# Per-token norm statistics of the first RMS norm taken from the transposed input tiles instead of a second load of x, with a scratch tile resized

A Trainium2 kernel in Tile, reviewed for correctness before it was run.

## The reference

~~~python
import jax, jax.numpy as jnp
from jax import lax
import numpy as np
D_MODEL = 2048
BATCH = 1
SEQ = 512
DEPTH = 1
N_META = 16
CONV_DIM = D_MODEL // 2
CONV_GROUPS = 16
CONV_K = 3
ATTN_HEADS = 16
HEAD_DIM = (D_MODEL - CONV_DIM) // ATTN_HEADS
ATTN_DIM = ATTN_HEADS * HEAD_DIM
PROJ_DIM = 3 * CONV_DIM + 3 * ATTN_DIM
D_FF = 4 * D_MODEL
GRID_W = 64
WIN_ROWS = 8
WIN_COLS = 16
COL_BLOCK = WIN_COLS
KEY_COL_BLOCK = 2 * WIN_COLS
RMS_EPS = 1e-6
NEG_INF = -1e30
kernel_name = "hybrid_shortconv_natten2d_block"
def rms_norm(x, g):
    xf = x.astype(jnp.float32)
    y = xf * lax.rsqrt(jnp.mean(xf * xf, axis=-1, keepdims=True) + RMS_EPS)
    return (y * g.astype(jnp.float32)).astype(x.dtype)
def short_conv_mixer(b_gate, c_gate, u, conv_w, conv_b):
    v = c_gate * u
    kern = conv_w.astype(v.dtype)[:, None, :]
    y = lax.conv_general_dilated(
        v, kern, window_strides=(1,), padding=[(CONV_K // 2, CONV_K // 2)],
        dimension_numbers=("NWC", "WIO", "NWC"), feature_group_count=v.shape[-1])
    return b_gate * (y + conv_b.astype(v.dtype))
def neighbourhood_attention(q, k, v, rpb):
    B, L, H, dh = q.shape
    S = L - N_META
    rows = S // GRID_W
    kh = min(WIN_ROWS, rows)
    nqb = GRID_W // COL_BLOCK
    scale = dh ** -0.5
    qm, km, vm = q[:, :N_META], k[:, :N_META], v[:, :N_META]
    qg = q[:, N_META:].reshape(B, rows, nqb, COL_BLOCK, H, dh)
    kg = k[:, N_META:].reshape(B, rows, GRID_W, H, dh)
    vg = v[:, N_META:].reshape(B, rows, GRID_W, H, dh)
    r = np.arange(rows)
    row_start = np.clip(r - kh // 2, 0, rows - kh)
    row_idx = row_start[:, None] + np.arange(kh)
    jb = np.arange(nqb)
    blk_start = np.clip(jb * COL_BLOCK - WIN_COLS // 2, 0, GRID_W - KEY_COL_BLOCK)
    col_idx = blk_start[:, None] + np.arange(KEY_COL_BLOCK)
    qc = jb[:, None] * COL_BLOCK + np.arange(COL_BLOCK)
    c0 = np.clip(qc - WIN_COLS // 2, 0, GRID_W - WIN_COLS)
    col_valid = (col_idx[:, None, :] >= c0[:, :, None]) & (col_idx[:, None, :] < c0[:, :, None] + WIN_COLS)
    dr_idx = row_idx - r[:, None] + (WIN_ROWS - 1)
    dc_idx = np.clip(col_idx[:, None, :] - qc[:, :, None] + (WIN_COLS - 1), 0, 2 * WIN_COLS - 2)
    gr = row_idx[:, :, None, None]
    gc = col_idx[None, None, :, :]
    k_win = kg[:, gr, gc]
    v_win = vg[:, gr, gc]
    bias = rpb[:, dr_idx[:, None, None, :, None], dc_idx[None, :, :, None, :]].astype(jnp.float32)
    bias = jnp.where(col_valid[None, None, :, :, None, :], bias, NEG_INF)
    s_win = jnp.einsum('brjihd,brkjmhd->bhrjikm', qg, k_win,
                       preferred_element_type=jnp.float32) * scale + bias[None]
    s_meta = jnp.einsum('brjihd,bnhd->bhrjin', qg, km,
                        preferred_element_type=jnp.float32) * scale
    n_win = kh * KEY_COL_BLOCK
    s = jnp.concatenate([s_meta, s_win.reshape(B, H, rows, nqb, COL_BLOCK, n_win)], axis=-1)
    p = jax.nn.softmax(s, axis=-1).astype(v.dtype)
    p_meta = p[..., :N_META]
    p_win = p[..., N_META:].reshape(B, H, rows, nqb, COL_BLOCK, kh, KEY_COL_BLOCK)
    o_real = (jnp.einsum('bhrjikm,brkjmhd->brjihd', p_win, v_win)
              + jnp.einsum('bhrjin,bnhd->brjihd', p_meta, vm)).reshape(B, S, H, dh)
    s_mm = jnp.einsum('bnhd,bmhd->bhnm', qm, km, preferred_element_type=jnp.float32) * scale
    p_mm = jax.nn.softmax(s_mm, axis=-1).astype(v.dtype)
    o_meta = jnp.einsum('bhnm,bmhd->bnhd', p_mm, vm)
    return jnp.concatenate([o_meta, o_real], axis=1).reshape(B, L, H * dh)
def setup_inputs(seed: int = 0) -> dict:
    key = jax.random.key(seed)
    ks = jax.random.split(key, 16)
    f32 = jnp.float32
    n = lambda k, shape, s: jax.random.normal(k, shape, f32) * s
    return {
        "x": n(ks[0], (BATCH, SEQ, D_MODEL), 1.0),
        "meta_tokens": n(ks[1], (N_META, D_MODEL), 1.0),
        "norm1_g": 1.0 + n(ks[2], (DEPTH, D_MODEL), 0.01),
        "w_in": n(ks[3], (DEPTH, D_MODEL, PROJ_DIM), D_MODEL ** -0.5),
        "conv_w": n(ks[4], (DEPTH, CONV_K, CONV_DIM), CONV_K ** -0.5),
        "conv_b": n(ks[5], (DEPTH, CONV_DIM), 0.01),
        "conv_norm_g": 1.0 + n(ks[6], (DEPTH, CONV_DIM), 0.01),
        "attn_rpb": n(ks[7], (DEPTH, ATTN_HEADS, 2 * WIN_ROWS - 1, 2 * WIN_COLS - 1), 0.02),
        "attn_norm_g": 1.0 + n(ks[8], (DEPTH, ATTN_DIM), 0.01),
        "w_out": n(ks[9], (DEPTH, D_MODEL, D_MODEL), D_MODEL ** -0.5),
        "norm2_g": 1.0 + n(ks[10], (DEPTH, D_MODEL), 0.01),
        "w_up": n(ks[11], (DEPTH, D_MODEL, D_FF), D_MODEL ** -0.5),
        "w_down": n(ks[12], (DEPTH, D_FF, D_MODEL), D_FF ** -0.5),
        "final_norm_g": 1.0 + n(ks[13], (D_MODEL,), 0.01),
    }
def reference(x, meta_tokens, norm1_g, w_in, conv_w, conv_b, conv_norm_g, attn_rpb,
              attn_norm_g, w_out, norm2_g, w_up, w_down, final_norm_g):
    B = x.shape[0]
    meta = jnp.broadcast_to(meta_tokens[None].astype(x.dtype), (B, N_META, D_MODEL))
    h_res = jnp.concatenate([meta, x], axis=1)
    L = h_res.shape[1]
    splits = [CONV_DIM, 2 * CONV_DIM, 3 * CONV_DIM,
              3 * CONV_DIM + ATTN_DIM, 3 * CONV_DIM + 2 * ATTN_DIM]
    for l in range(DEPTH):
        h = rms_norm(h_res, norm1_g[l])
        proj = h @ w_in[l].astype(h.dtype)
        b_gate, c_gate, u, q, k, v = jnp.split(proj, splits, axis=-1)
        y_conv = short_conv_mixer(b_gate, c_gate, u, conv_w[l], conv_b[l])
        y_attn = neighbourhood_attention(
            q.reshape(B, L, ATTN_HEADS, HEAD_DIM), k.reshape(B, L, ATTN_HEADS, HEAD_DIM),
            v.reshape(B, L, ATTN_HEADS, HEAD_DIM), attn_rpb[l])
        mix = jnp.concatenate([rms_norm(y_conv, conv_norm_g[l]),
                               rms_norm(y_attn, attn_norm_g[l])], axis=-1)
        h_res = h_res + mix @ w_out[l].astype(mix.dtype)
        h = rms_norm(h_res, norm2_g[l])
        h_res = h_res + jnp.square(jax.nn.relu(h @ w_up[l].astype(h.dtype))) @ w_down[l].astype(h.dtype)
    out = rms_norm(h_res, final_norm_g)
    return out[:, N_META:]
_first_inputs = setup_inputs
def setup_inputs(seed=0):
    import zlib
    import numpy as np
    out = dict(_first_inputs(seed))
    spreads = {}
    factors = {'norm1_g': 4.232,
     'conv_b': 64.0,
     'conv_norm_g': 54.336,
     'attn_rpb': 16.473,
     'attn_norm_g': 59.149,
     'norm2_g': 37.662,
     'final_norm_g': 30.874}
    for name, (base, spread) in spreads.items():
        noise = np.random.default_rng([zlib.crc32(name.encode()), seed]).standard_normal(out[name].shape)
        drawn = base * np.exp(spread * noise) if base else spread * noise
        out[name] = __import__('jax').numpy.asarray(drawn.astype(out[name].dtype))
    for name, factor in factors.items():
        out[name] = (out[name] * factor).astype(out[name].dtype)
    return out
_narrow_inputs = setup_inputs
def setup_inputs(seed=0):
    out = dict(_narrow_inputs(seed))
    wider = {'conv_norm_g': 7.91, 'attn_norm_g': 7.92, 'norm2_g': 5.56, 'final_norm_g': 6.25}
    for name, times in wider.items():
        mean = out[name].mean()
        out[name] = (mean + times * (out[name] - mean)).astype(out[name].dtype)
    return out
_drawn_inputs = setup_inputs
def setup_inputs(seed=0):
    import zlib
    import numpy as np
    out = dict(_drawn_inputs(seed))
    spreads = {}
    factors = {}
    for name, (base, spread) in spreads.items():
        noise = np.random.default_rng([zlib.crc32(name.encode()), seed]).standard_normal(out[name].shape)
        drawn = base * np.exp(spread * noise) if base else spread * noise
        out[name] = __import__('jax').numpy.asarray(drawn.astype(out[name].dtype))
    for name, factor in factors.items():
        out[name] = (out[name] * factor).astype(out[name].dtype)
    return out
~~~

## The kernel before

This version passed the check below.

~~~python
from contextlib import ExitStack, nullcontext
import concourse.bass as bass
import concourse.tile as tile
from concourse import mybir
from concourse.masks import make_identity
from concourse._compat import with_exitstack
F32 = mybir.dt.float32
F32R = mybir.dt.float32r
AF = mybir.ActivationFunctionType
ALU = mybir.AluOpType
P = 128
D = 2048
KT = D // P
SEQ = 512
NM = 16
L = NM + SEQ
NT = SEQ // P
CD = 1024
NPAIR = 8
DH = 64
GR, GC = 8, 64
DFF = 8192
FCH = 8
NCHUNK = DFF // (FCH * P)
EPS = 1e-6
SLAB = 1024
WARM = (10, 12)
MCOL = 256
BCOL = (0, 128, 272, 400)
KEYS = (0, 64, 192, 256)
KW = 272
HOLE = 3 * KW
SCOL = (0, KW, 2 * KW, 3 * KW + 64)
SW = 4 * KW + 64
NORM = (
    (0, 0, KW, 0),
    (1, KW, 64, HOLE),
    (1, KW + 64, KW - 64, KW + 64),
    (2, 2 * KW, KW, 2 * KW),
    (3, SCOL[3], KW, SCOL[3]),
)
SMETA = (256, 464, 608, 880)
BIAS = (
    (0, 0, 32, 16, 0),
    (272, 0, 24, 8, 1),
    (480, 24, 8, 32, 1),
    (544, 0, 8, 8, 1),
    (624, 8, 24, 16, 1),
    (896, 0, 32, 0, 2),
)
PT = ((1, 0, 3, 0), (2, 1, 3, 640), (0, 0, 2, 384), (3, 2, 2, 1024))
PTB = ((128, 0, 624, 1024), (336, 896, 480, 752))
PTC = (
    (0, 0, 4, (0, P), 0, 384),
    (1, 0, 2, (0, P), 128, 768),
    (1, 256, 2, (0, DH), 640, 384),
    (1, 256, 2, (DH, P), 256, 256),
)
def free_ap(base, dims):
    return bass.AP(tensor=base.tensor, offset=base.offset, ap=[base.ap[0], *dims])
class Ring:
    def __init__(self, *parts):
        self.slots = [(pool, bufs) for pool, bufs, n in parts for _ in range(n)]
        self.at = -1
    def next(self):
        self.at += 1
        return self.slots[self.at % len(self.slots)]
@with_exitstack
def hybrid_block_kernel(
    ctx: ExitStack,
    tc: tile.TileContext,
    x: bass.AP,
    xT: tuple,
    meta: bass.AP,
    norm1_g: bass.AP,
    w_in: bass.AP,
    conv_w: bass.AP,
    conv_b: bass.AP,
    conv_g: bass.AP,
    rpb: bass.AP,
    attn_g: bass.AP,
    w_out: bass.AP,
    norm2_g: bass.AP,
    w_up: bass.AP,
    w_down: bass.AP,
    final_g: bass.AP,
    mask: bass.AP,
    out: bass.AP,
):
    nc = tc.nc
    const = ctx.enter_context(tc.tile_pool(name="const", bufs=1, side="left"))
    wp = ctx.enter_context(tc.tile_pool(name="wp", bufs=1, side="left"))
    psum = ctx.enter_context(tc.tile_pool(name="psum", bufs=4, space=bass.MemoryType.PSUM))
    def bank(tag, name):
        return psum.tile([P, 512], F32, tag=tag, name=name)
    ident = const.tile([P, P], F32, name="ident")
    make_identity(nc, ident)
    mhalf = const.tile([P, NM], F32, name="mhalf")
    nc.vector.memset(mhalf, -0.5)
    par = const.tile([P, 64], F32, name="par")
    pm = const.tile([P, NT, 2, NM], F32, name="pm")
    cw, cb, cg, ag = par[:, 0:24].rearrange("p (t f) -> p t f", f=8), par[:, 24:32], par[:, 32:40], par[:, 40:48]
    g2T = par[:, 48:64]
    msk = const.tile([P, 3, 32], F32, name="msk")
    sqa = const.tile([P, SEQ], F32, name="sqa")
    rs_bc = const.tile([P, L], F32, name="rs_bc")
    x_v = x.rearrange("(r j i) d -> j i r d", j=NT, i=16)
    out_v = out.rearrange("(r j i) d -> j i r d", j=NT, i=16)
    def rstd(dst, ss, n, width):
        nc.gpsimd.tensor_scalar(dst, ss, 1.0 / n, EPS, op0=ALU.mult, op1=ALU.add)
        nc.gpsimd.tensor_tensor(dst, dst, mhalf[: dst.shape[0], :width], op=ALU.pow)
    wring = {}
    def load(src, name):
        pool, bufs = wring["raw"].next()
        raw = pool.tile([P, SLAB], F32, tag="raw", name=f"raw_{name}", bufs=bufs)
        nc.sync.dma_start(raw, src)
        return raw
    def part_tiles(name):
        pool, bufs = wring["split"].next()
        return [pool.tile([P, SLAB], F32R, tag=t, name=f"{t}_{name}", bufs=bufs) for t in ("whi", "wlo")]
    def parts(raw, b, name):
        hi, lo = part_tiles(name)
        split(hi, lo, raw)
        return (
            hi.rearrange("p (a b) -> p a b", b=b),
            lo.rearrange("p (a b) -> p a b", b=b),
        )
    def slab(src, b, name):
        return parts(load(src, name), b, name)
    def split(hi, lo, src, scale=None):
        if scale is None:
            nc.scalar.copy(hi, src)
            nc.vector.tensor_tensor(lo, src, hi.bitcast(F32), op=ALU.subtract)
        else:
            nc.scalar.activation(hi, src, AF.Copy, scale=scale)
            nc.vector.scalar_tensor_tensor(
                lo, src, scale, hi.bitcast(F32), op0=ALU.mult, op1=ALU.subtract
            )
    hTp = tc.alloc_tile_pool(name="hTp", bufs=1, side="right")
    h_hi = hTp.tile([P, KT, L], F32R, name="h_hi")
    h_lo = hTp.tile([P, KT, L], F32R, name="h_lo")
    cv = tc.alloc_tile_pool(name="cv", bufs=1, side="right")
    BBLK, CBLK, UBLK, QBLK, KBLK, VBLK = range(0, 48, 8)
    PER = SLAB // P
    ALL = [(272, lambda t, kt: t[:, kt, 0:272]), (256, lambda t, kt: t[:, kt, 272:528])]
    CONV = [(258, lambda t, kt: t[:, kt, 0:258]), (256, lambda t, kt: t[:, kt, 272:528])]
    REAL = [(512, lambda t, kt: free_ap(t[:, kt, 0:528], [[272, 2], [1, 256]]))]
    def project_kt(banks, sel, w, kt):
        wh, wl = w[0][:, kt % PER, :], w[1][:, kt % PER, :]
        for b, (_, cols) in zip(banks, sel):
            nc.tensor.matmul(b, lhsT=wh, rhs=cols(h_hi, kt), start=kt == 0, stop=False)
            nc.tensor.matmul(b, lhsT=wh, rhs=cols(h_lo, kt), start=False, stop=False)
        for b, (_, cols) in zip(banks, sel):
            nc.tensor.matmul(b, lhsT=wl, rhs=cols(h_hi, kt), start=False, stop=kt == KT - 1)
    def out_banks(sel, name, tag="mm"):
        return [bank(tag, f"mm_{name}_{i}")[:, :n] for i, (n, _) in enumerate(sel)]
    def project(blk, sel, name, tag="mm"):
        banks = out_banks(sel, name, tag)
        for s0 in range(0, KT, PER):
            w = slab(w_in[blk, s0 // PER], P, f"{name}_{s0}")
            for kt in range(s0, s0 + PER):
                project_kt(banks, sel, w, kt)
        return banks
    rs_real = free_ap(rs_bc, [[272, 2], [1, 256]])
    with tc.tile_pool(name="p0", bufs=1, side="left") as p0:
        wring["raw"] = Ring((wp, 3, 3))
        wring["split"] = Ring((wp, 3, 2), (p0, 2, 2))
        warm = p0.tile([P, 1], F32, name="warm")
        nc.scalar.activation(warm, mhalf[:, 0:1], AF.Square)
        ones = p0.tile([P, P], F32, name="ones")
        nc.vector.memset(ones, 1.0)
        pg = bank("aux", "pg")
        for _ in range(WARM[0]):
            nc.tensor.transpose(pg[:, P : 2 * P], in_=ident, identity=ident)
        g1r = p0.tile([KT, P], F32, name="g1r")
        g1T = p0.tile([P, KT], F32, name="g1T")
        mt = p0.tile([P, 256], F32, name="mt")
        junk = p0.tile([P, D // 2], mybir.dt.bfloat16, name="junk")
        meta_v = meta.rearrange("t (c f) -> (t c) f", f=256)
        nc.sync.dma_start(g1r, norm1_g.rearrange("(k p) -> k p", p=P))
        xTs, raws = [[], []], [[], []]
        for q in range(4):
            xTs[0].append(p0.tile([P, 4 * KW], F32, tag="xs", name=f"xT0_{q}", bufs=8))
        for a in range(2):
            for r, nm in zip(raws, "kv"):
                r.append(p0.tile([P, SLAB], F32, tag="raw", name=f"raw_{nm}0_{a}", bufs=4))
        half = [slice(i * SLAB // 2, (i + 1) * SLAB // 2) for i in range(2)]
        for q in range(4):
            a, cs = q // 2, half[q % 2]
            nc.sync.dma_start(xTs[0][q], xT[0][q])
            for r, blk in zip(raws, (KBLK, VBLK)):
                nc.sync.dma_start(r[a][:, cs], w_in[blk, a, :, cs])
        for q in range(4):
            xTs[1].append(p0.tile([P, 4 * KW], F32, tag="xs", name=f"xT1_{q}", bufs=8)[:, : 4 * 256])
            nc.sync.dma_start(xTs[1][q], xT[1][q])
        nc.sync.dma_start(mt[0:8], meta_v[120:128])
        nc.sync.dma_start(mt[8:128], meta_v[0:120])
        xt, q_raw = [], []
        for t in range(NT):
            xt.append([])
            for i in range(2):
                xt[t].append(p0.tile([P, 4 * KW], F32, tag="xs", name=f"xt{t}_{i}", bufs=8)[:, 0 : D // 2])
                x_last = nc.sync.dma_start(xt[t][i], x_v[t][:, :, i * D // 2 : (i + 1) * D // 2])
            if t == 1:
                q_raw += [load(w_in[QBLK, a], f"q0_{a}") for a in range(2)]
        rows = p0.tile([64, P], F32, name="rows")
        nc.sync.dma_start(rows[0:24], conv_w.rearrange("t (f p) -> (t f) p", p=P))
        for i, v in enumerate((conv_b, conv_g, attn_g)):
            nc.sync.dma_start(rows[24 + 8 * i : 32 + 8 * i], v.rearrange("(f p) -> f p", p=P))
        nc.sync.dma_start(rows[48:64], norm2_g.rearrange("(f p) -> f p", p=P))
        nc.tensor.transpose(pg[:, 0:KT], in_=g1r, identity=ident[0:KT, 0:KT])
        nc.vector.tensor_copy(g1T, pg[:, 0:KT])
        for _ in range(WARM[1]):
            nc.tensor.transpose(pg[:, P : 2 * P], in_=ident, identity=ident)
        def split_xT(i, q):
            n = ALL[i][0]
            cs = slice(0, n) if i == 0 else slice(L - n, L)
            for k in range(4):
                kt = 4 * q + k
                src = xTs[i][q][:, k * n : (k + 1) * n]
                split(h_hi[:, kt, cs], h_lo[:, kt, cs], src, scale=g1T[:, kt : kt + 1])
        banks = out_banks(ALL, "k0"), out_banks(ALL, "v0")
        ws = [[part_tiles(f"{nm}0_{a}") for a in range(2)] for nm in "kv"]
        by_kt = lambda w: [t.rearrange("p (a b) -> p a b", b=P) for t in w]
        for q in range(4):
            a, cs = q // 2, half[q % 2]
            split_xT(0, q)
            for r, w, b in zip(raws, ws, banks):
                hi, lo = w[a]
                split(hi[:, cs], lo[:, cs], r[a][:, cs])
                for kt in range(4 * q, 4 * q + 4):
                    project_kt(b[:1], ALL[:1], by_kt(w[a]), kt)
        for q in range(4):
            split_xT(1, q)
        for w, b in zip(ws, banks):
            for kt in range(KT):
                project_kt(b[1:], ALL[1:], by_kt(w[kt // PER]), kt)
        kps0, vps0 = banks
        ssm = p0.tile([P, 1], F32, name="ssm")
        tok = p0.tile([P, NM], F32, name="tok")
        nc.scalar.activation(junk[:, 0:256], mt, AF.Square, accum_out=ssm)
        nc.vector.tensor_reduce(tok, ident.rearrange("p (t c) -> p t c", c=8), axis=mybir.AxisListType.X, op=ALU.add)
        nc.vector.tensor_scalar_mul(tok, tok, ssm)
        nc.tensor.matmul(pg[:, 0:NM], lhsT=ones, rhs=tok, start=True, stop=True)
        rs_meta = rs_bc[:, MCOL : MCOL + NM]
        nc.vector.tensor_copy(rs_meta, pg[:, 0:NM])
        rstd(rs_meta, rs_meta, D, NM)
        nc.tensor.transpose(pg[:, 64:128], in_=rows, identity=ident[0:64, 0:64])
        nc.vector.tensor_copy(par, pg[:, 64:128])
        pr = bank("aux", "pr")
        for t in range(NT):
            s2 = p0.tile([P, 2], F32, name=f"s2{t}")
            ss = p0.tile([P, 1], F32, name=f"ss{t}")
            diag = p0.tile([P, P], F32, tag="diag", name=f"diag{t}", bufs=NT)
            for i in range(2):
                nc.scalar.activation(junk, xt[t][i], AF.Square, accum_out=s2[:, i : i + 1])
            nc.gpsimd.tensor_tensor(ss, s2[:, 0:1], s2[:, 1:2], op=ALU.add)
            rstd(ss, ss, D, 1)
            d_last = nc.vector.tensor_scalar_mul(diag, ident, ss)
            p_last = nc.tensor.matmul(pr[:, t * P : (t + 1) * P], lhsT=ones, rhs=diag, start=True, stop=True)
        nc.vector.tensor_copy(rs_real, pr.rearrange("p (a b) -> p a b", a=2))
        wring["split"] = Ring((wp, 3, 3))
        (qps0,) = out_banks(REAL, "q0", "aux")
        for a in range(2):
            w = parts(q_raw[a], P, f"q0_{a}")
            for kt in range(a * PER, (a + 1) * PER):
                with tc.issue_after(p_last.ins) if kt >= 12 else nullcontext():
                    project_kt([qps0], REAL, w, kt)
        wring["raw"] = Ring((wp, 3, 3))
        with tc.issue_after(x_last.ins), tc.issue_after(d_last.ins):
            kps1 = project(KBLK + 1, ALL, "k1", "aux")
    with tc.issue_after(x_last.ins):
        nc.sync.dma_start(msk, mask)
    xap = tc.alloc_tile_pool(name="xap", bufs=1, side="left")
    xa_hi = xap.tile([P, 8, SEQ], F32R, name="xa_hi")
    xa_lo = xap.tile([P, 8, SEQ], F32R, name="xa_lo")
    xe = tc.alloc_tile_pool(name="xe", bufs=1, side="left")
    xc2 = []
    def xc_tiles(pool, n):
        for i in range(n):
            f = len(xc2)
            hi = pool.tile([P, 2, SEQ], F32R, name=f"xc_hi{f}")
            lo = pool.tile([P, 2, SEQ], F32R, name=f"xc_lo{f}")
            xc2.append((hi, lo))
    xc_tiles(xe, 1)
    with tc.tile_pool(name="at", bufs=1, side="left") as at:
        bt = at.tile([P, GR, 2, 48], F32, name="bt")
        nc.gpsimd.memset(bt, 0.0)
        vTm = at.tile([P, 2, NM], F32, name="vTm")
        vm2 = at.tile([P, 2, P], F32R, name="vm2")
        pm2 = at.tile([P, SEQ], F32R, name="pm2")
        k_lo = [at.tile([P, L], F32R, name=f"k_lo{hh}") for hh in range(2)]
        pT_hi = at.tile([P, 1280], F32R, name="pT_hi")
        pT_lo = at.tile([P, 1280], F32R, name="pT_lo")
        v2 = at.tile([P, 4, 2, P], F32R, name="v2")
        nc.gpsimd.memset(vTm, 0.0)
        for t in (vm2, pm2, *k_lo, pT_hi, pT_lo):
            nc.gpsimd.memset(t.bitcast(F32), 0.0)
        for p in range(NPAIR):
            bt_v = bt.rearrange("p k h u -> p (k h) u")
            for i in range(16):
                src = bass.AP(
                    tensor=rpb.tensor,
                    offset=rpb.offset + p * 15 * 62,
                    ap=[[62, GR], [31, 16], [1, 31]],
                )
                nc.sync.dma_start(bt_v[i * GR : (i + 1) * GR, :, i + 1 : i + 32], src)
            own = [slice(hh * DH, (hh + 1) * DH) for hh in range(2)]
            other = own[::-1]
            kps = (kps0, kps1)[p] if p < 2 else project(KBLK + p, ALL, f"k{p}")
            k2 = [at.tile([P, L], F32R, tag=f"k2{hh}", name=f"k{p}_{hh}") for hh in range(2)]
            tk = at.tile([P, L], F32, tag="tmp", name=f"tk{p}", bufs=2)
            for b, cs in zip(kps, (slice(0, 272), slice(272, 528))):
                nc.vector.tensor_tensor(tk[:, cs], b, rs_bc[:, cs], op=ALU.mult)
            for k, kl, a, o in zip(k2, k_lo, own, other):
                nc.scalar.copy(k[a], tk[a])
                nc.vector.tensor_copy(k[o], tk[a])
                nc.vector.tensor_tensor(kl[a], tk[a], k[a].bitcast(F32), op=ALU.subtract)
            qps = qps0 if p == 0 else project(QBLK + p, REAL, f"q{p}")[0]
            q2 = [at.tile([P, SEQ], F32R, tag=f"q2{hh}", name=f"q{p}_{hh}") for hh in range(2)]
            tq = at.tile([P, L], F32, tag="tmp", name=f"tq{p}", bufs=2)[:, :SEQ]
            two = lambda t: t.rearrange("p (a b) -> p a b", a=2)
            nc.vector.scalar_tensor_tensor(two(tq), two(qps), DH**-0.5, rs_real, op0=ALU.mult, op1=ALU.mult)
            for q, a, o in zip(q2, own, other):
                nc.scalar.copy(q[a], tq[a])
                nc.vector.tensor_tensor(q[o], tq[a], q[a].bitcast(F32), op=ALU.subtract)
            ss = []
            for hh in range(2):
                h = 2 * p + hh
                s = at.tile([P, SW], F32, tag="s", name=f"s{h}", bufs=2)
                ss.append(s)
                for c, m0, n, u0, m in BIAS:
                    nc.gpsimd.tensor_tensor(
                        s[:, c : c + n * GR].rearrange("p (i k) -> p i k", k=GR),
                        free_ap(bt[:, GR - 1, hh, u0 : u0 + n], [[1, n], [-96, GR]]),
                        free_ap(msk[:, m, m0 : m0 + n], [[1, n], [0, GR]]),
                        op=ALU.add,
                    )
                s_meta = [
                    free_ap(s[:, SMETA[j] :], [[SMETA[3 - j] - SMETA[j], 2], [1, NM]]) for j in range(2)
                ]
                for sm in s_meta:
                    nc.gpsimd.memset(sm, 0.0)
                mx = at.tile([P, 4], F32, tag="mx", name=f"mx{h}", bufs=2)
                sm = at.tile([P, 4], F32, tag="sm", name=f"sm{h}", bufs=2)
                rc = at.tile([P, 4], F32, tag="rc", name=f"rc{h}", bufs=2)
                for j, c0 in enumerate(KEYS):
                    sp = bank("aux", f"sp{h}_{j}")[:, :KW]
                    sj = s[:, SCOL[j] : SCOL[j] + KW]
                    qj, ks = q2[hh][:, j * P : (j + 1) * P], slice(c0, c0 + KW)
                    nc.tensor.matmul(sp, lhsT=qj, rhs=k2[hh][:, ks], start=True, stop=False)
                    nc.tensor.matmul(sp, lhsT=qj, rhs=k_lo[hh][:, ks], start=False, stop=True)
                    nc.vector.tensor_tensor_reduce(
                        out=sj, in0=sp, in1=sj, op0=ALU.add, op1=ALU.max,
                        scale=1.0, scalar=-3.0e38, accum_out=mx[:, j : j + 1],
                    )
                nc.vector.tensor_scalar_mul(mx, mx, -1.0)
                for j in range(NT):
                    sj = s[:, SCOL[j] : SCOL[j] + KW]
                    nc.scalar.activation(sj, sj, AF.Exp, bias=mx[:, j : j + 1], accum_out=sm[:, j : j + 1])
                nc.vector.reciprocal(rc, sm)
                for j, c, n, to in NORM:
                    nc.vector.tensor_scalar_mul(s[:, to : to + n], s[:, c : c + n], rc[:, j : j + 1])
                for j in range(2):
                    nc.gpsimd.tensor_copy(pm[:, j :: 3 - 2 * j, hh, :][:, 0:2], s_meta[j])
            vps = vps0 if p == 0 else project(VBLK + p, ALL, f"v{p}")
            vT = at.tile([P, L], F32, tag="tmp", name=f"vT{p}", bufs=2)
            for b, cs in zip(vps, (slice(0, 272), slice(272, 528))):
                nc.vector.tensor_tensor(vT[:, cs], b, rs_bc[:, cs], op=ALU.mult)
            for hh, rows in enumerate(own):
                nc.gpsimd.tensor_copy(vTm[rows, hh, :], vT[rows, MCOL : MCOL + NM])
            pv = bank("aux", f"pv_{p}")
            for n, c in enumerate(BCOL):
                nc.tensor.transpose(pv[:, n * P : (n + 1) * P], in_=vT[:, c : c + P], identity=ident)
            pvm = bank("aux", f"pvm_{p}")
            nc.tensor.transpose(pvm[0 : 2 * NM, 0:P], in_=vTm.rearrange("p h n -> p (h n)"), identity=ident)
            nc.tensor.transpose(pvm[:, P : 2 * P], in_=pm.rearrange("p j h n -> p (j h n)"), identity=ident)
            pv_v = pv.rearrange("p (a h d) -> p a h d", h=2, d=DH)
            for hh, (a, o) in enumerate(zip(own, other)):
                split(v2[:, :, hh, a], v2[:, :, hh, o], pv_v[:, :, hh, :])
                split(vm2[0:32, hh, a], vm2[0:32, hh, o], pvm[0:32, a])
            nc.vector.tensor_copy(vm2[32:64], vm2[0:32].bitcast(F32))
            for j in range(NT):
                js = slice(j * P, (j + 1) * P)
                split(pm2[0:32, js], pm2[32:64, js], pvm[32 * j : 32 * (j + 1), P : 2 * P])
            sh = at.tile([P, SEQ], F32, tag="sh", name=f"sh{p}")
            o = at.tile([P, SEQ], F32, tag="o", name=f"o{p}")
            for hh in range(2):
                h = 2 * p + hh
                s = ss[hh]
                banks = []
                for i, cols in enumerate(PTB):
                    yb = bank("aux", f"yb{h}_{i}")
                    for n, c in enumerate(cols):
                        nc.tensor.transpose(yb[:, n * P : (n + 1) * P], in_=s[:, c : c + P], identity=ident)
                    banks.append(yb)
                for i, z0, w0, (r0, r1), c, step in PTC:
                    hi, lo = (free_ap(t[r0:r1, c : c + 1], [[step, w0], [1, P]]) for t in (pT_hi, pT_lo))
                    split(hi, lo, banks[i][r0:r1, z0 : z0 + w0 * P].rearrange("p (a b) -> p a b", b=P))
                ob = bank("aux", f"ob{h}")
                nc.tensor.matmul(ob, lhsT=vm2[:, hh, :], rhs=pm2, start=True, stop=False, skip_group_check=True)
                for n, (b, j0, w, c0) in enumerate(PT):
                    for t in (pT_hi, pT_lo):
                        nc.tensor.matmul(
                            ob[:, j0 * P : (j0 + w) * P], lhsT=v2[:, b, hh, :], rhs=t[:, c0 : c0 + w * P],
                            start=False, stop=n == 3 and t is pT_lo, skip_group_check=True,
                        )
                nc.scalar.copy(sh[own[hh]], ob[other[hh]])
                nc.vector.tensor_tensor(o[own[hh]], ob[own[hh]], sh[own[hh]], op=ALU.add)
            split(xa_hi[:, p, :], xa_lo[:, p, :], o, scale=ag[:, p : p + 1])
            if p == 0:
                nc.scalar.activation(sqa, o, AF.Square)
            else:
                ysq = at.tile([P, SEQ], F32, tag="sh", name=f"ysq{p}")
                nc.scalar.activation(ysq, o, AF.Square)
                nc.gpsimd.tensor_tensor(sqa, sqa, ysq, op=ALU.add)
    xcp = tc.alloc_tile_pool(name="xcp", bufs=1, side="left")
    xc_tiles(xcp, 3)
    xc = [(hi[:, i, :], lo[:, i, :]) for hi, lo in xc2 for i in range(2)]
    sqc = xcp.tile([P, SEQ], F32, name="sqc")
    vb = [cv.tile([P, 516], F32, name=f"vb{i}", bufs=1) for i in range(2)]
    for t in vb:
        nc.gpsimd.memset(t[:, 513:516], 0.0)
    for f in range(8):
        ups = project(UBLK + f, CONV, f"u{f}")
        ub = cv.tile([P, 514], F32, tag="ub", name=f"ub{f}")
        for b, us, cs in zip(ups, (slice(0, 258), slice(258, 514)), (slice(0, 258), slice(272, 528))):
            nc.vector.tensor_tensor(ub[:, us], b, rs_bc[:, cs], op=ALU.mult)
            nc.gpsimd.tensor_tensor(ub[:, us], ub[:, us], rs_bc[:, cs], op=ALU.mult)
        cps = project(CBLK + f, CONV, f"c{f}")
        v = vb[f % 2]
        vn = v[:, 1:513].rearrange("p (r j i) -> p j i r", j=4, i=16)
        nc.vector.tensor_tensor(v[:, 0:1], cps[0][:, MCOL : MCOL + 1], ub[:, MCOL : MCOL + 1], op=ALU.mult)
        for n, c in ((0, 0), (1, 258)):
            nc.vector.tensor_tensor(
                vn[:, 2 * n : 2 * n + 2],
                cps[n][:, 0:256].rearrange("p (j i r) -> p j i r", j=2, i=16),
                ub[:, c : c + 256].rearrange("p (j i r) -> p j i r", j=2, i=16),
                op=ALU.mult,
            )
        t = cv.tile([P, SEQ], F32, tag="t", name=f"t{f}")
        nc.vector.tensor_scalar(
            t, v[:, 0:512], cw[:, 0, f : f + 1], cb[:, f : f + 1], op0=ALU.mult, op1=ALU.add
        )
        nc.vector.scalar_tensor_tensor(t, v[:, 1:513], cw[:, 1, f : f + 1], t, op0=ALU.mult, op1=ALU.add)
        nc.vector.scalar_tensor_tensor(t, v[:, 2:514], cw[:, 2, f : f + 1], t, op0=ALU.mult, op1=ALU.add)
        (bps,) = project(BBLK + f, REAL, f"b{f}")
        z = cv.tile([P, SEQ], F32, tag="z", name=f"z{f}")
        nc.vector.tensor_tensor(
            z.rearrange("p (a b) -> p a b", a=2), bps.rearrange("p (a b) -> p a b", a=2), rs_real, op=ALU.mult
        )
        nc.vector.tensor_tensor(
            z.rearrange("p (j i r) -> p j i r", j=4, i=16),
            z.rearrange("p (j i r) -> p j i r", j=4, i=16),
            t.rearrange("p (r j i) -> p j i r", j=4, i=16),
            op=ALU.mult,
        )
        split(*xc[f], z, scale=cg[:, f : f + 1])
        if f == 0:
            nc.scalar.activation(sqc, z, AF.Square)
        else:
            zsq = cv.tile([P, SEQ], F32, tag="t", name=f"zsq{f}")
            nc.scalar.activation(zsq, z, AF.Square)
            nc.gpsimd.tensor_tensor(sqc, sqc, zsq, op=ALU.add)
    cv.release()
    hTp.release()
    accp = ctx.enter_context(tc.tile_pool(name="accp", bufs=1, side="right"))
    acc = [accp.tile([P, D], F32, name=f"acc{t}") for t in range(NT)]
    for t in range(NT):
        nc.sync.dma_start(acc[t], x_v[t])
    h2p = tc.alloc_tile_pool(name="h2p", bufs=1, side="right")
    h2_hi = h2p.tile([P, KT, SEQ], F32R, name="h2_hi")
    h2_lo = h2p.tile([P, KT, SEQ], F32R, name="h2_lo")
    sq2 = h2p.tile([P, NT, 4], F32, name="sq2")
    rs2 = accp.tile([P, NT], F32, name="rs2")
    def group_rstd(sq, name):
        pss = bank("aux", f"pss_{name}")
        for t in range(NT):
            nc.tensor.matmul(pss[:, t : t + 1], lhsT=sq[:, t * P : (t + 1) * P], rhs=mhalf[:, 0:1], start=True, stop=True)
        ss = const.tile([P, NT], F32, name=f"ss_{name}")
        nc.vector.tensor_copy(ss, pss[:, :NT])
        rs = const.tile([P, NT], F32, name=f"rs_{name}")
        rstd(rs, ss, -0.5 * CD, NT)
        return rs
    def mm3(o, ah, al, wh, wl, start, stop):
        nc.tensor.matmul(o, lhsT=ah, rhs=wh, start=start, stop=False)
        nc.tensor.matmul(o, lhsT=ah, rhs=wl, start=False, stop=False)
        nc.tensor.matmul(o, lhsT=al, rhs=wh, start=False, stop=stop)
    xa = [(xa_hi[:, f, :], xa_lo[:, f, :]) for f in range(8)]
    halves = [("a", xa, CD, group_rstd(sqa, "a")), ("c", xc, 0, group_rstd(sqc, "c"))]
    tags = ["mm", "aux"]
    turn = 0
    def transpose_h2(g):
        for t in range(NT):
            junk = h2p.tile([P, 512], mybir.dt.bfloat16, tag="junk", name=f"junk{g}_{t}")
            nc.scalar.activation(
                junk, acc[t][:, g * 512 : (g + 1) * 512], AF.Square, accum_out=sq2[:, t, g : g + 1]
            )
        for kt in range(4 * g, 4 * g + 4):
            pt = bank("aux", f"p2t{kt}")
            for t in range(NT):
                nc.tensor.transpose(
                    pt[:, t * P : (t + 1) * P], in_=acc[t][:, kt * P : (kt + 1) * P], identity=ident
                )
            split(h2_hi[:, kt, :], h2_lo[:, kt, :], pt, scale=g2T[:, kt : kt + 1])
    for g in range(4):
        c0 = g * 512
        for nm, xs, row, rs in halves:
            bs = [bank("mm" if nm == "a" else "aux", f"o_{nm}{c0}_{t}") for t in range(NT)]
            for s0 in range(0, 8, 2):
                wh, wl = slab(w_out[g, (row // P + s0) // 2], 512, f"o{nm}{c0}_{s0}")
                for k in range(2):
                    kt = s0 + k
                    for t in range(NT):
                        ts = slice(t * P, (t + 1) * P)
                        mm3(bs[t], xs[kt][0][:, ts], xs[kt][1][:, ts], wh[:, k, :], wl[:, k, :], kt == 0, kt == 7)
            for t in range(NT):
                a = acc[t][:, c0 : c0 + 512]
                nc.vector.scalar_tensor_tensor(a, bs[t], rs[:, t : t + 1], a, op0=ALU.mult, op1=ALU.add)
            if nm == "a" and g > 0:
                with tc.high_priority():
                    transpose_h2(g - 1)
    transpose_h2(3)
    nc.vector.tensor_reduce(rs2, sq2, axis=mybir.AxisListType.X, op=ALU.add)
    nc.vector.tensor_scalar(rs2, rs2, 1.0 / D, EPS, op0=ALU.mult, op1=ALU.add)
    nc.vector.reciprocal(rs2, rs2)
    xcp.release()
    xe.release()
    xap.release()
    wp2 = ctx.enter_context(tc.tile_pool(name="wp2", bufs=1, side="left"))
    wring["raw"] = Ring((wp, 3, 3), (wp2, 2, 2))
    wring["split"] = Ring((wp, 3, 3), (wp2, 3, 3))
    mp = ctx.enter_context(tc.tile_pool(name="mp", bufs=1, side="left"))
    tags = ["mm", "aux"]
    turn = 0
    for ch in range(NCHUNK):
        a_hi, a_lo = [], []
        for f in range(0, FCH, 2):
            bs = [bank(tags[turn], f"u{ch}_{f}_{i}") for i in range(2)]
            for s0 in range(0, KT, 4):
                wh, wl = slab(w_up[(ch * FCH + f) // 2, s0 // 4], 256, f"up{ch}_{f}_{s0}")
                for k in range(4):
                    kt = s0 + k
                    xh, xl = h2_hi[:, kt, :], h2_lo[:, kt, :]
                    for i in range(2):
                        h, l = wh[:, k, i * P : (i + 1) * P], wl[:, k, i * P : (i + 1) * P]
                        nc.tensor.matmul(bs[i], lhsT=h, rhs=xh, start=kt == 0, stop=False)
                        nc.tensor.matmul(bs[i], lhsT=h, rhs=xl, start=False, stop=False)
                        nc.tensor.matmul(bs[i], lhsT=l, rhs=xh, start=False, stop=kt == KT - 1)
            for i in range(2):
                r = mp.tile([P, SEQ], F32, tag="r", name=f"r{ch}_{f}_{i}", bufs=2)
                ah = mp.tile([P, SEQ], F32R, tag="a_hi", name=f"ah{ch}_{f}_{i}", bufs=FCH)
                al = mp.tile([P, SEQ], F32R, tag="a_lo", name=f"al{ch}_{f}_{i}", bufs=FCH)
                nc.scalar.activation(r, bs[i], AF.Relu)
                nc.vector.tensor_tensor(r, r, r, op=ALU.mult)
                split(ah, al, r)
                a_hi.append(ah)
                a_lo.append(al)
        turn ^= 1
        last = ch == NCHUNK - 1
        k0 = ch * FCH
        for c0 in (0, 512, 1024) if last else (0, 512, 1024, 1536):
            n = 512
            if last and c0 == 0:
                h2p.release()
                pf = ctx.enter_context(tc.tile_pool(name="pf", bufs=1, side="right"))
                gF = pf.tile([P, D], F32, name="gF")
                nc.sync.dma_start(gF, final_g.partition_broadcast(P))
                sq = pf.tile([P, NT, 5], F32, name="sq")
                junk = [pf.tile([P, 512], F32, name=f"junk{i}") for i in range(2)]
            bs = [bank(tags[turn], f"d{ch}_{c0}_{t}") for t in range(NT)]
            turn ^= 1
            per = SLAB // n
            for s0 in range(0, FCH, per):
                wh, wl = slab(w_down[c0 // n, (k0 + s0) // 2], n, f"dn{ch}_{c0}_{s0}")
                for k in range(per):
                    kt = s0 + k
                    for t in range(NT):
                        ts = slice(t * P, (t + 1) * P)
                        mm3(bs[t][:, :n], a_hi[kt][:, ts], a_lo[kt][:, ts], wh[:, k, :], wl[:, k, :], kt == 0, kt == FCH - 1)
            for t in range(NT):
                a = acc[t][:, c0 : c0 + n]
                nc.vector.scalar_tensor_tensor(a, bs[t][:, :n], rs2[:, t : t + 1], a, op0=ALU.mult, op1=ALU.add)
                if last:
                    i = c0 // n
                    nc.scalar.activation(junk[t % 2], a, AF.Square, accum_out=sq[:, t, i : i + 1])
                    nc.vector.tensor_tensor(a, a, gF[:, c0 : c0 + n], op=ALU.mult)
    wk = []
    for s0 in range(0, FCH, 2):
        wh, wl = slab(w_down[3, (k0 + s0) // 2], 512, f"dlast{s0}")
        wk += [(wh[:, k, :], wl[:, k, :]) for k in range(2)]
    for t in range(NT):
        e = pf.tile([P, 1], F32, name=f"e{t}")
        nc.gpsimd.tensor_tensor(e, sq[:, t, 0:1], sq[:, t, 1:2], op=ALU.add)
        nc.gpsimd.tensor_tensor(e, e, sq[:, t, 2:3], op=ALU.add)
        nc.gpsimd.tensor_scalar(e, e, 1.0 / D, EPS, op0=ALU.mult, op1=ALU.add)
        ts = slice(t * P, (t + 1) * P)
        halves = 2 if t == NT - 1 else 1
        n = 512 // halves
        for i in range(halves):
            b = bank(tags[turn], f"dl_{t}_{i}")
            cs = slice(i * n, (i + 1) * n)
            for kt in range(FCH):
                wh, wl = wk[kt]
                mm3(b[:, :n], a_hi[kt][:, ts], a_lo[kt][:, ts], wh[:, cs], wl[:, cs], kt == 0, kt == FCH - 1)
            c = slice(1536 + i * n, 1536 + (i + 1) * n)
            a = acc[t][:, c]
            nc.vector.scalar_tensor_tensor(a, b[:, :n], rs2[:, t : t + 1], a, op0=ALU.mult, op1=ALU.add)
            nc.scalar.activation(junk[t % 2][:, :n], a, AF.Square, accum_out=sq[:, t, 3 + i : 4 + i])
            nc.vector.tensor_tensor(a, a, gF[:, c], op=ALU.mult)
            if i + 1 < halves:
                nc.gpsimd.tensor_scalar(e, sq[:, t, 3 + i : 4 + i], 1.0 / D, e, op0=ALU.mult, op1=ALU.add)
        last_sq = sq[:, t, 2 + halves : 3 + halves]
        rs = pf.tile([P, 1], F32, name=f"rsf{t}")
        nc.gpsimd.tensor_scalar(rs, last_sq, 1.0 / D, e, op0=ALU.mult, op1=ALU.add)
        nc.gpsimd.tensor_tensor(rs, rs, mhalf[:, 0:1], op=ALU.pow)
        for i in range(4):
            c = slice(i * 512, (i + 1) * 512)
            o = acc[t][:, c]
            if i % 2:
                nc.scalar.activation(o, o, AF.Copy, scale=rs)
            else:
                nc.vector.tensor_scalar_mul(o, o, rs)
            nc.sync.dma_start(out_v[t][:, :, c], o)
def window_mask():
    import numpy as np
    i = np.arange(16)
    m = np.empty((16, GR, 3, 32), np.float32)
    for n, (c, start) in enumerate(((0, 0), (16, 8), (48, 32))):
        c0 = np.clip(c + i - 8, 0, GC - 16)[:, None]
        k = start + np.arange(32)[None, :]
        m[:, :, n, :] = np.where((k >= c0) & (k < c0 + 16), 0.0, -1e30)[:, None, :]
    return m.reshape(P, 3, 32)
_INS = ['x', 'meta_tokens', 'norm1_g', 'w_in', 'conv_w', 'conv_b', 'conv_norm_g', 'attn_rpb',
        'attn_norm_g', 'w_out', 'norm2_g', 'w_up', 'w_down', 'final_norm_g']
def kernel(**inputs):
    import numpy as np
    import concourse.bacc as _bacc
    import concourse.tile as _tile
    from concourse import mybir as _mybir
    from concourse.bass_utils import run_bass_kernel_spmd as _run
    lay = {k: np.asarray(inputs[k]) for k in _INS}
    for k in _INS:
        if k not in ('meta_tokens', 'final_norm_g'):
            lay[k] = lay[k][0]
    lay['attn_rpb'] = lay['attn_rpb'].reshape(NPAIR, 2, 15, 31).transpose(0, 2, 1, 3)[:, ::-1]
    for k, r, c in (('w_in', 8, 128), ('w_out', 2, 512), ('w_up', 4, 256), ('w_down', 2, 512)):
        w = lay[k]
        w = w.reshape(w.shape[0] // (r * P), r, P, w.shape[1] // c, c).transpose(3, 0, 2, 1, 4)
        lay[k] = w.reshape(*w.shape[:3], r * c)
    xt = lay['x'].reshape(GR, NT, 16, D).transpose(1, 2, 0, 3).reshape(SEQ, D)
    mt = lay['meta_tokens']
    for i, v in enumerate(([xt[:256], mt[NM - 1 :], mt[: NM - 1]], [xt[256:]])):
        v = np.concatenate(v).T.reshape(4, 4, P, -1).transpose(0, 2, 1, 3)
        lay[f'xT{i}'] = v.reshape(4, P, -1)
    lay['mask'] = window_mask()
    nc = _bacc.Bacc("TRN2", target_bir_lowering=False, num_devices=1)
    arrays, args = {}, {}
    for name, a in lay.items():
        a = np.ascontiguousarray(a)
        arrays[f"in_{name}_dram"] = a
        args[name] = nc.dram_tensor(f"in_{name}_dram", a.shape, _mybir.dt.from_np(a.dtype), kind="ExternalInput").ap()
    out = nc.dram_tensor("out_0_dram", (SEQ, D), F32, kind="ExternalOutput").ap()
    args = [args['x'], (args['xT0'], args['xT1']), *(args[k] for k in _INS[1:]), args['mask'], out]
    with _tile.TileContext(nc, schedule_with_timeline_sim=True) as tc:
        hybrid_block_kernel(tc, *args)
    r = _run(nc, [arrays], core_ids=[0])
    return r.results[0]["out_0_dram"].reshape(1, SEQ, D)
~~~

## The change

The first RMS norm's sum of squares is now computed from the `xT` tiles that the projections already hold, so the second, token-major load of `x` and the load of `meta` in this phase are dropped. Each tile is squared in place on ScalarE and folded by VectorE adds. Matmuls against `ones` then give one token per partition, a single `rstd` handles all five groups, and diagonal matmuls broadcast the result into `rs_bc`. In the first query projection only kt 14 and 15, no longer kt 12 to 15, are issued behind the last diagonal matmul by an explicit edge, and the `junk` scratch tile in `h2p` is resized.

~~~diff
--- before.py
+++ after.py
@@ -173,11 +173,8 @@
         for _ in range(WARM[0]):
             nc.tensor.transpose(pg[:, P : 2 * P], in_=ident, identity=ident)
         g1r = p0.tile([KT, P], F32, name="g1r")
         g1T = p0.tile([P, KT], F32, name="g1T")
-        mt = p0.tile([P, 256], F32, name="mt")
-        junk = p0.tile([P, D // 2], mybir.dt.bfloat16, name="junk")
-        meta_v = meta.rearrange("t (c f) -> (t c) f", f=256)
         nc.sync.dma_start(g1r, norm1_g.rearrange("(k p) -> k p", p=P))
         xTs, raws = [[], []], [[], []]
         for q in range(4):
             xTs[0].append(p0.tile([P, 4 * KW], F32, tag="xs", name=f"xT0_{q}", bufs=8))
@@ -192,23 +189,14 @@
                 nc.sync.dma_start(r[a][:, cs], w_in[blk, a, :, cs])
         for q in range(4):
             xTs[1].append(p0.tile([P, 4 * KW], F32, tag="xs", name=f"xT1_{q}", bufs=8)[:, : 4 * 256])
             nc.sync.dma_start(xTs[1][q], xT[1][q])
-        nc.sync.dma_start(mt[0:8], meta_v[120:128])
-        nc.sync.dma_start(mt[8:128], meta_v[0:120])
-        xt, q_raw = [], []
-        for t in range(NT):
-            xt.append([])
-            for i in range(2):
-                xt[t].append(p0.tile([P, 4 * KW], F32, tag="xs", name=f"xt{t}_{i}", bufs=8)[:, 0 : D // 2])
-                x_last = nc.sync.dma_start(xt[t][i], x_v[t][:, :, i * D // 2 : (i + 1) * D // 2])
-            if t == 1:
-                q_raw += [load(w_in[QBLK, a], f"q0_{a}") for a in range(2)]
+        q_raw = [load(w_in[QBLK, a], f"q0_{a}") for a in range(2)]
         rows = p0.tile([64, P], F32, name="rows")
         nc.sync.dma_start(rows[0:24], conv_w.rearrange("t (f p) -> (t f) p", p=P))
         for i, v in enumerate((conv_b, conv_g, attn_g)):
             nc.sync.dma_start(rows[24 + 8 * i : 32 + 8 * i], v.rearrange("(f p) -> f p", p=P))
-        nc.sync.dma_start(rows[48:64], norm2_g.rearrange("(f p) -> f p", p=P))
+        x_last = nc.sync.dma_start(rows[48:64], norm2_g.rearrange("(f p) -> f p", p=P))
         nc.tensor.transpose(pg[:, 0:KT], in_=g1r, identity=ident[0:KT, 0:KT])
         nc.vector.tensor_copy(g1T, pg[:, 0:KT])
         for _ in range(WARM[1]):
             nc.tensor.transpose(pg[:, P : 2 * P], in_=ident, identity=ident)
@@ -235,38 +223,46 @@
         for w, b in zip(ws, banks):
             for kt in range(KT):
                 project_kt(b[1:], ALL[1:], by_kt(w[kt // PER]), kt)
         kps0, vps0 = banks
-        ssm = p0.tile([P, 1], F32, name="ssm")
-        tok = p0.tile([P, NM], F32, name="tok")
-        nc.scalar.activation(junk[:, 0:256], mt, AF.Square, accum_out=ssm)
-        nc.vector.tensor_reduce(tok, ident.rearrange("p (t c) -> p t c", c=8), axis=mybir.AxisListType.X, op=ALU.add)
-        nc.vector.tensor_scalar_mul(tok, tok, ssm)
-        nc.tensor.matmul(pg[:, 0:NM], lhsT=ones, rhs=tok, start=True, stop=True)
-        rs_meta = rs_bc[:, MCOL : MCOL + NM]
-        nc.vector.tensor_copy(rs_meta, pg[:, 0:NM])
-        rstd(rs_meta, rs_meta, D, NM)
         nc.tensor.transpose(pg[:, 64:128], in_=rows, identity=ident[0:64, 0:64])
         nc.vector.tensor_copy(par, pg[:, 64:128])
-        pr = bank("aux", "pr")
-        for t in range(NT):
-            s2 = p0.tile([P, 2], F32, name=f"s2{t}")
-            ss = p0.tile([P, 1], F32, name=f"ss{t}")
-            diag = p0.tile([P, P], F32, tag="diag", name=f"diag{t}", bufs=NT)
-            for i in range(2):
-                nc.scalar.activation(junk, xt[t][i], AF.Square, accum_out=s2[:, i : i + 1])
-            nc.gpsimd.tensor_tensor(ss, s2[:, 0:1], s2[:, 1:2], op=ALU.add)
-            rstd(ss, ss, D, 1)
-            d_last = nc.vector.tensor_scalar_mul(diag, ident, ss)
-            p_last = nc.tensor.matmul(pr[:, t * P : (t + 1) * P], lhsT=ones, rhs=diag, start=True, stop=True)
-        nc.vector.tensor_copy(rs_real, pr.rearrange("p (a b) -> p a b", a=2))
         wring["split"] = Ring((wp, 3, 3))
         (qps0,) = out_banks(REAL, "q0", "aux")
+        w_q = [parts(q_raw[a], P, f"q0_{a}") for a in range(2)]
+        sums = []
+        for i, (n, _) in enumerate(ALL):
+            for q in range(4):
+                nc.scalar.activation(xTs[i][q], xTs[i][q], AF.Square)
+                if q > 0:
+                    nc.vector.tensor_tensor(xTs[i][0], xTs[i][0], xTs[i][q], op=ALU.add)
+            tot = xTs[i][0]
+            nc.vector.tensor_tensor(tot[:, : 2 * n], tot[:, : 2 * n], tot[:, 2 * n :], op=ALU.add)
+            nc.vector.tensor_tensor(tot[:, :n], tot[:, :n], tot[:, n : 2 * n], op=ALU.add)
+            sums.append(tot[:, :n])
+        rst = p0.tile([P, NT + 1], F32, name="rst")
+        nc.gpsimd.memset(rst, 1.0)
+        for t in range(NT + 1):
+            c, n = (t % 2 * P, P) if t < NT else (MCOL, NM)
+            nc.tensor.matmul(
+                pg[0:n, 8 * t : 8 * t + 1], lhsT=sums[t // 2 % 2][:, c : c + n], rhs=ones[:, 0:1], start=True, stop=True
+            )
+        nc.vector.tensor_copy(rst[:, 0:NT], free_ap(pg[:, 0:1], [[8, NT]]))
+        nc.vector.tensor_copy(rst[0:NM, NT : NT + 1], pg[0:NM, 8 * NT : 8 * NT + 1])
+        rstd(rst, rst, D, NT + 1)
+        pr = bank("aux", "pr")
+        for t in range(NT + 1):
+            n = P if t < NT else NM
+            diag = p0.tile([P, P], F32, tag="diag", name=f"diag{t}", bufs=NT + 1)[:, :n]
+            d_last = nc.vector.tensor_scalar_mul(diag, ident[:, :n], rst[:, t : t + 1])
+            dst = pr[:, t * P : (t + 1) * P] if t < NT else pg[:, 64 : 64 + NM]
+            p_last = nc.tensor.matmul(dst, lhsT=ones, rhs=diag, start=True, stop=True)
+        nc.vector.tensor_copy(rs_real, pr.rearrange("p (a b) -> p a b", a=2))
+        nc.vector.tensor_copy(rs_bc[:, MCOL : MCOL + NM], pg[:, 64 : 64 + NM])
         for a in range(2):
-            w = parts(q_raw[a], P, f"q0_{a}")
             for kt in range(a * PER, (a + 1) * PER):
-                with tc.issue_after(p_last.ins) if kt >= 12 else nullcontext():
-                    project_kt([qps0], REAL, w, kt)
+                with tc.issue_after(p_last.ins) if kt >= 14 else nullcontext():
+                    project_kt([qps0], REAL, w_q[a], kt)
         wring["raw"] = Ring((wp, 3, 3))
         with tc.issue_after(x_last.ins), tc.issue_after(d_last.ins):
             kps1 = project(KBLK + 1, ALL, "k1", "aux")
     with tc.issue_after(x_last.ins):
@@ -491,9 +487,9 @@
     tags = ["mm", "aux"]
     turn = 0
     def transpose_h2(g):
         for t in range(NT):
-            junk = h2p.tile([P, 512], mybir.dt.bfloat16, tag="junk", name=f"junk{g}_{t}")
+            junk = h2p.tile([P, 960], mybir.dt.bfloat16, tag="junk", name=f"junk{g}_{t}")[:, :512]
             nc.scalar.activation(
                 junk, acc[t][:, g * 512 : (g + 1) * 512], AF.Square, accum_out=sq2[:, t, g : g + 1]
             )
         for kt in range(4 * g, 4 * g + 4):
~~~

## The check

The check is the build for the chip, then a run in the instruction-level simulator with its race detector on. The run must end, and the outputs must be finite and agree with the reference within bounds. The ways it can end:

A. it passes
B. a data race: two accesses to the same memory (SBUF, PSUM or DRAM) that nothing orders, a PSUM bank conflict among them
C. a semaphore race: a wait that different increments can meet, or an increment or clear that is not ordered with a wait and can change what the wait sees
D. deadlock or hang: instructions wait on each other for ever, whether the build finds the cycle, the simulator stops, or the run times out
E. NaN or inf turns up in an output or on the way
F. wrong values: finite, but they differ from the reference by more than the check allows
G. a read of memory that was never written or still holds another tile's data, or an access out of bounds
H. the build refuses the kernel: no space, an operand or instruction that the hardware rules do not allow, or a check of the builder such as low-precision accumulation
I. the chip stops the program with an error

## The review, before the run

**In-place squaring.** `nc.scalar.activation(xTs[i][q], xTs[i][q], AF.Square)` destroys tiles that `split_xT` reads on ScalarE and VectorE. Every `split_xT` call comes earlier in the code, so Tile orders the overwrite. Tag `xs` has `bufs=8` and now exactly eight tiles, so no slot is reused. The squares are of raw x, since g1 is applied only while writing `h_hi`/`h_lo`.

**Folding.** The layout is `[P, 4*n]` with kt = 4q+k at column k*n. The q adds, then `2 * n`, then `n`, leave the sum over 16 kt. For n=272 the full width is 1088, the tile's width. For n=256 the AP was already cut to 1024, so no unwritten tail is read.

**Token mapping.**
- `t // 2 % 2` gives 0,0,1,1,0, and c gives 0,128,0,128,256.
- t=2,3 read `xT1`, tokens 256..511, which `rs_real` places at columns 272..527.
- t=4 reads columns 256..271, meta in the order 15,0..14, and goes back to `MCOL` in that same order.

**PSUM bank `pg`.** The sums land in columns 0,8,16,24,32, each with start and stop set. As the Trainium skill's PSUM page states, a first matmul clears bits and not data, so earlier columns survive. `group_rstd` already relies on this. `free_ap(pg[:, 0:1], [[8, NT]])` reads four columns written on all 128 partitions. The meta column is read only on partitions 0..15. The meta broadcast overwrites `pg[:, 64:80]`, but the copy of 64..127 into `par` precedes it and is tracked.

**`rst`.** `memset(rst, 1.0)` covers partitions 16..127 of column 4. After `rstd` these are finite (about 45) and multiply zeros of `ident[:, :16]`, so no NaN arises.

**Broadcast.** `ones` times `diag` gives rst[c,t] on every partition. `diag` has five buffers for five tiles.

**Slots.**
- Tag `aux` holds pg, pr, q0 and k1_0. k1_1 needs pg or pr released, and both are copied out without depending on k1.
- Tag `mm` still holds k0 and v0, two banks each.
- `whi`/`wlo` in `wp`: k0_0, k0_1, q0_0 fill three; q0_1 waits for k0_0's second-half matmuls. These depend only on `split_xT(1, q)`. k1_0 waits for k0_1 and k1_8 for q0_0.
- `raw` in `wp`: k1_8 waits only for the split of q0_0.

**Issue edges.** `p_last` is the fifth diagonal matmul; kt 14 and 15 follow it. It depends on `d_last`, which depends on no q0 or k1 work, so there is no cycle. `x_last` is the `norm2_g` DMA, still on the sync engine and ahead of the k1 loads.

**Numerics.** Only the fp32 summation order changes; `EPS`, 1/D and the power are unchanged. `meta` is now an unused input, harmless because its data arrives through `xT0`.

**SBUF, the least trusted place.** `h2p.tile([P, 960], ...)` raises `junk` from 1024 to 1920 bytes, and `h2p` lives beside `wp2` and `mp`. Bytes per partition, padded to 32:
- const 6016, wp 36864, wp2 32768, mp 36864
- accp 32800, h2p 65536+64+1920 = 67520
- total 212832

The Trainium skill's SBUF page leaves about 208 KiB, 212992, after the descriptor scratch, so 160 bytes remain. Any reservation the builder makes for its own constants must fit there. The attention phase of the passing version sums the same way to about 212640, so the account is close to the real limit. The new total is only 192 bytes above that. During the output projection the total is about 210784. The p0 phase shrank.

`[:, :512]` keeps the scratch output the right shape, and the accumulate output is unchanged.

Chances: A 86%, B 1%, C 1%, D 3%, E 1%, F 2%, G 1%, H 4%, I 1%.

Forecast: A

## The result

The version passed the check. It also gave the right result on a Trainium2 chip.

## Why

The kernel holds because every value the shorter statistics path needs is already on chip, and the overwrites come after the last reads in code order.

**Squaring in place.** `nc.scalar.activation(xTs[i][q], xTs[i][q], AF.Square)` destroys the raw tiles. Their only other readers are the `split_xT(0, q)` and `split_xT(1, q)` calls, all written earlier, so Tile orders those reads before the overwrite. Tag `xs` now has four `xT0` and four `xT1` tiles for `bufs=8`, so no slot is reused. Had the summing block stood above the `split_xT(1, q)` loop, Tile would have kept that order too. The projections of the `xT1` tokens would then have used squares and sums of squares: finite wrong values and no race (not run).

**Fold width.** Each tile holds four kt groups of n columns. The adds over q, then over `2 * n`, then over `n`, give the sum over all 16 kt. For i = 1 the tile was cut with `[:, : 4 * 256]`, so the fold stays inside written columns.

**Token placement.** Over t = 0..4, `t // 2 % 2` gives 0, 0, 1, 1, 0 and the column start gives 0, 128, 0, 128, 256. The fifth group is the 16 meta columns in their stored order, and they return to `MCOL` in that order. Picking the wrong half for t = 2 or 3 would scale tokens by other tokens' norms (not run).

**The partly filled column.** The meta sums reach only `rst[0:NM, NT : NT + 1]`, while `rstd(rst, rst, D, NT + 1)` runs on all 128 partitions. `nc.gpsimd.memset(rst, 1.0)` fills the rest; those entries become about 45 and meet zeros of `ident[:, :n]`. Without the memset, `rstd` would read entries of `rst` that nothing had written, and the simulator refuses a read of memory that was never written (not run).

**Bank `pg`.** The single-column matmuls each start and stop at once, so a later start clears written-bits but not earlier sums. `group_rstd` packs one bank the same way in the version that passed. Columns 64..79 are reused for the meta broadcast after `par` is copied out of 64..127, and the two touch the same tile, so the order is tracked.

**Slots and issue edges.** `p_last` and `d_last` depend on the squares, the folds and `rst`, and on no q0 or k1 matmul. The edges on q0 from kt 14 and on the k1 splits therefore close no cycle. The split tiles of `q0_1` take the slot of `k0_0`, whose last readers are second-half matmuls written earlier. Banks `pg` and `pr` are copied out without needing k1, so the second k1 bank gets its slot.

**SBUF.** With `junk` at 1920 bytes, the phase holding `wp2`, `mp`, `accp` and `h2p` sums to 212832 bytes per partition, against about 208 KiB. By that count a width of 1056 elements would be over (not run).

The pass shows that the build accepted the space. It does not show the exact margin, since the count is arithmetic from the code. Nothing shown says what the wider `junk` changes, whether the kernel became faster, or how much q0 work overlaps the statistics.

## On a chip

A simulator pass leaves open what the chip inherits: the Trainium skill's PSUM page says a kernel starts with whatever written-bits the previous kernel on that core left in the same process, and with all of them set in a fresh one. In the changed code the matmuls into `pg` and `pr` carry `start=True`, and the reported Trainium2 run gave the right result. That these flags mattered there rests on the code and the page; no run isolates it.

## The review in hindsight

The forecast was right. What decided it was tracing each reused buffer to its last earlier reader: "Every `split_xT` call comes earlier in the code, so Tile orders the overwrite."

Two further steps closed places where a plausible fault would sit. The five values of `t // 2 % 2` were worked out against the column layout. The unfilled part of `rst` was followed through `rstd` to the zeros of `ident`, so the NaN suspicion ended at the memset line.

The most doubtful place, the space beside `wp2` and `mp`, was handled with a full sum and compared with the attention phase, which had already been built at about 212640 bytes. That comparison gave better support than the nominal limit alone. The fit still depended on any reservation the builder makes for its own constants fitting in what was left, and the review said so.

## What to carry to other kernels

When a buffer is reused in place to save a load, list every reader of the old contents and check that each stands earlier in the code: Tile keeps the written order even when that order is wrong. When one tile gathers groups of unequal height, check that the entries the short group leaves are filled before a full-height operation reads them, because a zero factor does not remove a NaN. When a scratch tile grows, redo the byte sum for every phase in which its pool is alive, and compare it with a phase that has already been built.
